# A change to a kernel

A Trainium2 kernel in Tile for eight cores. Each change is traced through the code before it is run; then its result is given, and at the end why.

## The inputs

From the reference program:

~~~python
D_MODEL = 2048
BATCH = 1
SEQ = 256
DEPTH = 1
CHUNK = 64
M_WIDTH = D_MODEL // 2
R_WIDTH = D_MODEL - M_WIDTH
M_HEADS = 4
M_HEAD_DIM = M_WIDTH // M_HEADS
R_BLOCKS = 8
R_BLOCK_DIM = R_WIDTH // R_BLOCKS
CONV_WIDTH = 4
LRU_C = 8.0
N_GROUPS = 4
EXPERTS_PER_GROUP = 8
N_EXPERTS = N_GROUPS * EXPERTS_PER_GROUP
TOP_K = 2
D_EXPERT = D_MODEL // 4
MOE_BLOCK = 128
EPS = 1e-6
IN_SPLITS = [M_WIDTH, M_WIDTH, M_WIDTH, M_WIDTH, M_HEADS, M_HEADS, R_WIDTH, R_WIDTH]
IN_WIDTH = sum(IN_SPLITS)
kernel_name = 'hybrid_mlstm_rglru_hmoe_block'
_first_inputs = setup_float32
_narrow_inputs = setup_float32
~~~

The reference program's inputs, by name, type and shape, before any split over the cores:

~~~text
x: bfloat16 [1, 256, 2048]
c: bfloat16 [1, 2048]
w_ada: bfloat16 [1, 2048, 12288]
b_ada: bfloat16 [1, 12288]
w_in: bfloat16 [1, 2048, 6152]
b_gates: bfloat16 [1, 8]
conv_qk: bfloat16 [1, 4, 2048]
mh_norm_g: bfloat16 [1, 1024]
lru_conv_w: bfloat16 [1, 4, 1024]
lru_conv_b: bfloat16 [1, 1024]
w_lru_a: bfloat16 [1, 8, 128, 128]
b_lru_a: bfloat16 [1, 1024]
w_lru_x: bfloat16 [1, 8, 128, 128]
b_lru_x: bfloat16 [1, 1024]
lru_lambda: bfloat16 [1, 1024]
lru_norm_g: bfloat16 [1, 1024]
w_out: bfloat16 [1, 2048, 2048]
w_group: bfloat16 [1, 2048, 4]
b_group: bfloat16 [1, 4]
w_router: bfloat16 [1, 2048, 32]
b_router: bfloat16 [1, 32]
w_e_gate: bfloat16 [1, 32, 2048, 512]
w_e_up: bfloat16 [1, 32, 2048, 512]
w_e_down: bfloat16 [1, 32, 512, 2048]
final_g: bfloat16 [2048]
~~~

## The kernel

This version passes the check below. Parts that the changes do not touch are left out, as marked.

~~~python
import numpy as np
from contextlib import ExitStack
from concourse import bass, mybir
BF = mybir.dt.bfloat16
F32 = mybir.dt.float32
I32 = mybir.dt.int32
OP = mybir.AluOpType
AF = mybir.ActivationFunctionType
AX = mybir.AxisListType
A4 = ("core_a", "core_b")
A8 = ("core_a", "core_b", "hbm")
ALL = [list(range(8))]
EPS = 1e-6
LN64 = 4.1588830833596715
def input_shard_spec():
    return {
        "mh_norm_g": (None, A4),
        "lru_conv_w": (None, None, A4),
        "lru_conv_b": (None, A4),
        "b_lru_a": (None, A4),
        "b_lru_x": (None, A4),
        "lru_lambda": (None, A4),
# ... lines 23 to 30 left out
def kernel(tc, ins, outs):
    nc = tc.nc
    V, S, G, T, Y = nc.vector, nc.scalar, nc.gpsimd, nc.tensor, nc.sync
    NU = 7
    tab = np.zeros((8, 140), np.float32)
    for r in range(8):
        tab[r, r] = 1.0
# ... lines 38 to 40 left out
        tab[r, 84:108] = 1.0
        tab[r, 108:116] = 128.0
    sel_tab = nc.inline_tensor(tab)
    pid = nc.partition_id()
    h4 = pid // 2
    par = pid % 2
    with tc.sbuf_pool(name="cst", bufs=1) as cst, tc.sbuf_pool(name="wring", bufs=11) as wring, \
            tc.sbuf_pool(name="big", bufs=3) as big, tc.sbuf_pool(name="sm", bufs=2) as sm, \
            tc.psum_pool(name="pa", bufs=4) as pa, tc.psum_pool(name="pb", bufs=4) as pb:
        def bank(pool=pb):
            return pool.tile([128, 512], F32, name="bank")
        def wtile():
            return wring.tile([128, 4096], BF, name="w")
        def bigt(dt=BF):
            return big.tile([128, 4096], BF, name="bigt")
        ag1 = cst.tile([128, 8, 4], F32, name="ag1")
        agh = cst.tile([128, 8, 38], F32, name="agh")
        yall = cst.tile([128, 8, 2, 256], BF, name="yall")
        x1all = cst.tile([128, 8, 2, 256], BF, name="x1all")
        lgall = cst.tile([128, 8, 2, 37], F32, name="lgall")
        rs = yall
        fin = x1all
        fss = cst.tile([128, 8, 2], F32, name="fss")
        stream = []
        def dep(inst, other, sync=False):
            tc.add_manual_dep(inst.ins, other.ins.name, mybir.DependencyInfo(mybir.DependencyClass.Sync if sync else mybir.DependencyClass.NoSync, mybir.DependencyReason.DATA), reason="order")
        def bulk1(out, in_, **kw):
            d = Y.dma_start(out=out, in_=in_, **kw)
            if len(stream) >= 4:
                dep(d, stream[-4], True)
            stream.append(d)
        def bulk(out, in_, split, **kw):
            for q in range(4):
                if split == 1 and out.shape[1] == 2:
                    o, i = out[:, q // 2, (q % 2) * 1024:(q % 2 + 1) * 1024], in_[:, q // 2, (q % 2) * 1024:(q % 2 + 1) * 1024]
                else:
                    w = out.shape[1] // 4
                    o, i = out[:, q * w:(q + 1) * w], in_[:, q * w:(q + 1) * w]
                bulk1(o, i, **kw)
        def table(name, after):
            p = S.preload_act_table_set(name)
            if after is not None:
                dep(p, after)
            return p
        cT = cst.tile([128, 16], BF, name="cT")
        Y.dma_start(out=cT[:], in_=ins["c"][0].rearrange("(p a) -> p a", a=16))
        prow = cst.tile([14, 256], BF, name="prow")
        cq = ins["conv_qk"][0].rearrange("j (g c) -> j g c", g=2)
        Y.dma_start(out=prow[0:4, :], in_=cq[:, 0, bass.ds(h4 * 256, 256)])
        x_sb = big.tile([128, 2, 2048], BF, name="bigt")
# ... lines 91 to 93 left out
        idf = cst.tile([128, 128], F32, name="idf")
        G.memset(idf[:], 0.0)
        G.affine_select(out=idf[:], in_=idf[:], compare_op=OP.not_equal, fill=1.0, base=0, pattern=[[-1, 128]], channel_multiplier=1)
        brow = cst.tile([6, 256], BF, name="brow")
        G.dma_start(out=brow[:], in_=ins["b_ada"][0].rearrange("(s r c) -> s r c", s=6, r=8)[:, bass.ds(pid, 1), :].rearrange("s r c -> s (r c)"))
        G.dma_start(out=prow[4:8, :], in_=cq[:, 1, bass.ds(h4 * 256, 256)])
        for i, n in enumerate(["mh_norm_g", "lru_conv_b", "b_lru_a", "b_lru_x", "lru_lambda", "lru_norm_g"]):
            G.dma_start(out=prow[8 + i:9 + i, :], in_=ins[n][:])
        G.dma_start(out=prow[0:4, :], in_=ins["lru_conv_w"][0], cond=par > 0)
        wav = ins["w_ada"][0].rearrange("(p a) (s r c) -> p a s r c", p=128, s=6, r=8)
        wada = {}
        def load_ada(s):
            t = wtile()
            v = t[:].rearrange("p (a c) -> p a c", c=256)
            bulk(v, wav[:, :, s, bass.ds(pid, 1), :].rearrange("p a r c -> p a (r c)"), 8)
            wada[s] = v
        load_ada(1)
        load_ada(0)
        wr = cst.tile([128, 2, 36], BF, name="wr")
        bg = cst.tile([1, 8], BF, name="bg")
        brt = cst.tile([1, 36], BF, name="brt")
        fgb = cst.tile([128, 256], BF, name="fgb")
        wlr = cst.tile([128, 2, 2, 128], BF, name="wlr")
        oh = cst.tile([128, 140], F32, name="oh")
        xsh = cst.tile([128, 2, 256], BF, name="xsh")
        wiv = ins["w_in"][0].rearrange("(a p) c -> p a c", p=128)
        c0 = par * 4104
        def load_in(c, cond=None):
            t = wtile()
            v = t[:].rearrange("p (a c) -> p a c", c=256)
            kw = {} if cond is None else dict(cond=cond)
            bulk(v, wiv[:, :, bass.ds(c, 256)], 8, **kw)
            return v
# ... lines 127 to 129 left out
        wg = cst.tile([128, 16, 8], BF, name="wg")
        Y.dma_start(out=wg[:], in_=wiv[:, :, 4096:4104])
        G.dma_start(out=oh[:], in_=sel_tab[bass.ds(pid, 1), :].rearrange("o c -> (o c)").partition_broadcast(128))
        G.dma_start(out=bg[:], in_=ins["b_gates"][:])
# ... lines 134 to 138 left out
        G.dma_start(out=wr[:, :, 0:4], in_=ins["w_group"][0].rearrange("(i p) c -> p i c", p=128))
        G.dma_start(out=wr[:, :, 4:36], in_=ins["w_router"][0].rearrange("(i p) c -> p i c", p=128))
        G.dma_start(out=brt[:, 0:4], in_=ins["b_group"][:])
        G.dma_start(out=brt[:, 4:36], in_=ins["b_router"][:])
# ... lines 143 to 150 left out
        wex0 = []
        for k, n_ in enumerate(("w_e_gate", "w_e_up", "w_e_down")):
# ... lines 153 to 159 left out
        idb = cst.tile([128, 128], BF, name="idb")
        V.tensor_copy(idb[:], idf[:])
        onef = cst.tile([128, 128], F32, name="onef")
        V.memset(onef[:], 1.0)
        oneb = cst.tile([128, 256], BF, name="oneb")
        V.memset(oneb[:], 1.0)
        e6 = cst.tile([6, 6, 2], BF, name="e6")
        V.memset(e6[:], 0.0)
        V.tensor_copy(e6[:, :, 0], idf[0:6, 0:6])
        upf = cst.tile([128, 128], F32, name="upf")
        G.affine_select(out=upf[:], in_=onef[:], compare_op=OP.is_ge, fill=0.0, base=0, pattern=[[1, 128]], channel_multiplier=-1)
        sub = cst.tile([128, 128], BF, name="sub")
        G.affine_select(out=sub[:], in_=oneb[:, 0:128], compare_op=OP.is_gt, fill=0.0, base=0, pattern=[[1, 128]], channel_multiplier=-1)
        neg = cst.tile([128, 128], F32, name="neg")
        V.tensor_scalar(neg[:], upf[:], -1e30, 1e30, OP.mult, OP.add)
        e32 = cst.tile([128, 16, 128], BF, name="e32")
        e16 = cst.tile([128, 16], BF, name="e16")
        V.memset(e16[:], 0.0)
        V.tensor_tensor(e16[0:32, :], idf[0:32, 0:16], idf[0:32, 16:32], OP.add)
        G.tensor_copy(e32[:], e16[:].unsqueeze(2).broadcast_to([128, 16, 128]))
        iot = cst.tile([128, 256], BF, name="iot")
        G.iota(iot[:], pattern=[[1, 256]], base=1, channel_multiplier=0, allow_small_or_imprecise_dtypes=True)
        epst = cst.tile([128, 3], F32, name="epst")
# ... lines 183 to 185 left out
        eps = epst[:, 0:1]
        def rsq(out, ssum, scale, tb=None):
            i = S.activation(out, ssum, AF.Ln, bias=eps, scale=scale)
            if tb is not None:
                dep(i, tb)
            return S.activation(out, out, AF.Exp, scale=-0.5)
        with tc.collective(replica_groups=ALL, sems=11, shared_outs=[ag1[:], agh[:], yall[:], x1all[:], lgall[:], fss[:]]) as cc:
            ct = sm.tile([128, 16], F32, name="ct")
# ... lines 194 to 197 left out
            cs = sm.tile([128, 16], F32, name="cs")
            V.tensor_tensor(cs[:], ct[:], cT[:], OP.mult)
            chl = cst.tile([128, 16, 2], BF, name="chl")
            V.tensor_copy(chl[:, :, 0], cs[:])
            V.tensor_tensor(chl[:, :, 1], cs[:], chl[:, :, 0], OP.subtract)
            mod = cst.tile([128, 6, 2], F32, name="mod")
            def adaln(segs, after=None):
                p = bank()
                pv = p[:, 0:24].rearrange("p (s i k) -> p s i k", s=6, i=2)
# ... lines 207 to 216 left out
            ss = cst.tile([128, 3], F32, name="ss")
            rst = cst.tile([128, 2], F32, name="rst")
            sq = big.tile([128, 2, 2048], BF, name="bigt")
# ... lines 220 to 248 left out
            my1 = cst.tile([128, 4], F32, name="my1")
# ... lines 250 to 254 left out
            pc = cst.tile([128, 2, 14], F32, name="pc")
# ... lines 256 to 266 left out
            dg = mx.tile([128, 2, 2, 4, 128], BF, name="dg")
# ... lines 268 to 271 left out
            rawA = mx.tile([128, 2, 259], BF, name="rawA")
            rawB = mx.tile([128, 2, 259], BF, name="rawB")
# ... lines 274 to 284 left out
            ls = cst.tile([128, 2], F32, name="ls")
            lab = sm.tile([128, 2], F32, name="lab")
# ... lines 287 to 291 left out
            dep(lamf, lasth)
            def inproj(w, raw, after, mid=None):
                ps = [bank(pa), bank(pa)]
                for a in range(16):
# ... lines 296 to 304 left out
                return m
            def conv(k, raw, p, after=None):
                for i in range(2):
                    for j in range(4):
                        m = T.matmul(p[:, i * 256:(i + 1) * 256], dg[:, k, i, j, :], raw[:, i, j:j + 256], start=(j == 0), stop=(j == 3))
                        if after is not None:
                            dep(m, after)
                            after = None
                return m
# ... lines 314 to 321 left out
            ysend = cst.tile([128, 2, 256], BF, name="ysend")
            gm = mx.tile([128, 2, 2, 4], F32, name="gm")
            V.tensor_tensor(gm[:].rearrange("p t k c -> p (t k) c"), gp[:, 0:16].rearrange("p (t c) -> p t c", c=4),
                            oh[:, 32:36].unsqueeze(1).broadcast_to([128, 4, 4]), OP.mult)
            gif = mx.tile([128, 2, 2], F32, name="gif")
            V.tensor_reduce(gif[:].rearrange("p t k -> p (t k)"), gm[:].rearrange("p t k c -> p (t k) c"), AX.X, OP.add)
            ig, fg = gif[:, :, 0], gif[:, :, 1]
            lf = mx.tile([128, 2], F32, name="lf")
            ab = mx.tile([128, 2], F32, name="ab")
# ... lines 331 to 336 left out
            lfb = mx.tile([128, 2, 128], F32, name="lfb")
            for t in range(2):
                V.tensor_scalar(lfb[:, t], onef[:], lf[:, t:t + 1], None, OP.mult)
            fp = bank()
            def cums(after):
                dep(T.matmul(fp[:, 0:1], upf[:], lf[:, 0:1], start=True, stop=True), after)
                T.matmul(fp[:, 1:2], onef[:], lf[:, 0:1], start=True, stop=False)
                T.matmul(fp[:, 1:2], upf[:], lf[:, 1:2], start=False, stop=True)
                T.matmul(fp[:, 256:384], lfb[:, 0], upf[:], start=True, stop=True)
                T.matmul(fp[:, 384:512], lfb[:, 0], onef[:], start=True, stop=False)
                return T.matmul(fp[:, 384:512], lfb[:, 1], upf[:], start=False, stop=True)
            m = inproj(wB, rawB, m, cums)
            xr = mx.tile([128, 2, 256], F32, name="xr")
            xrb = mx.tile([128, 2, 256], BF, name="xrb")
# ... lines 351 to 353 left out
            ac = mx.tile([128, 2], F32, name="ac")
            V.tensor_tensor(ac[:], ig, fp[:, 0:2], OP.subtract)
            acb = mx.tile([128, 2], F32, name="acb")
            V.tensor_scalar(acb[:], ac[:], -LN64, None, OP.add)
            dgA = mx.tile([128, 2, 128], F32, name="dgA")
            for t in range(2):
                V.tensor_scalar(dgA[:, t], idf[:], ac[:, t:t + 1], None, OP.mult)
            wrf = cst.tile([128, 2, 36], F32, name="wrf")
            G.tensor_copy(wrf[:], wr[:])
            b8 = cst.tile([1, 36], F32, name="b8")
            G.tensor_scalar(b8[:], brt[:], 0.125, None, OP.mult)
            with tc.If(evn) as cnd:
# ... lines 366 to 368 left out
                zer = mx.tile([128, 256], F32, name="zer")
                V.memset(zer[:], 0.0)
                M = mx.tile([128, 256], F32, name="M")
                V.tensor_tensor_scan(M[:], ap[:, 0:256], zer[:], 0.0, OP.max, OP.max)
                X = mx.tile([128, 3, 128], F32, name="X")
# ... lines 374 to 376 left out
                E = mx.tile([128, 3, 128], F32, name="E")
                dep(S.activation(E[:, 0:2], X[:, 0:2], AF.Exp, bias=acb[:, 0:1], scale=-1.0), tb)
                S.activation(E[:, 2], X[:, 2], AF.Exp, bias=acb[:, 1:2], scale=-1.0)
                emb = mx.tile([128, 256], F32, name="emb")
# ... lines 381 to 385 left out
                for k, p in enumerate((cvA, cvB)):
                    th = mx.tile([128, 512], F32, name=f"th{k}")
                    lastk = S.activation(th[:], p[:], AF.Tanh, scale=0.5)
                    dep(lastk, tb)
                    qt = mx.tile([128, 2, 256], BF, name=f"qk{k}")
# ... lines 391 to 393 left out
                va = mx.tile([128, 2, 256], BF, name="va")
# ... lines 395 to 408 left out
                P = mx.tile([128, 3, 128], BF, name="P")
                V.tensor_tensor(P[:].rearrange("p a c -> p (a c)"), sp[:, 0:384], E[:].rearrange("p a c -> p (a c)"), OP.mult)
                og = mx.tile([128, 2, 256], F32, name="og")
                gh = mx.tile([128, 2], F32, name="gh")
                V.tensor_scalar(gh[:], pc[:, :, 8], 0.5, None, OP.mult)
                def oproj(i, lo, hi, p, after):
                    for a in range(lo, hi):
                        m = T.matmul(p[:, 0:256], wD[:, a, i * 128:(i + 1) * 128], hnT[:, a], start=(a == 0), stop=(a == 15))
                        if after is not None:
                            dep(m, after)
                            after = None
                    return m
# ... lines 421 to 426 left out
                den = mx.tile([128, 256], F32, name="den")
                d2 = mx.tile([128, 256], BF, name="d2")
# ... lines 429 to 434 left out
                nsq = mx.tile([128, 2, 256], BF, name="nsq")
# ... lines 436 to 449 left out
                ng = mx.tile([128, 2, 256], F32, name="nog")
# ... lines 451 to 463 left out
            with cnd.Else():
                hb = mx.tile([128, 2, 2], F32, name="hb")
# ... lines 466 to 468 left out
                for k in range(2):
                    p = bank()
                    tt = mx.tile([128, 2, 256], F32, name=f"tg{k}")
# ... lines 472 to 478 left out
                aa = mx.tile([128, 2, 256], F32, name="og")
# ... lines 480 to 482 left out
                ge = mx.tile([128, 2, 256], F32, name="th0")
                gq = mx.tile([128, 2, 256], F32, name="th1")
                V.scalar_tensor_tensor(gq[:], gr, 0.044715, gr, OP.mult, OP.mult)
                V.scalar_tensor_tensor(gq[:], gq[:], 1.0, gr, OP.add, OP.mult)
                tl_ = mx.tile([128, 2, 256], F32, name="tl")
# ... lines 488 to 504 left out
                ysq = mx.tile([128, 2, 256], BF, name="nsq")
                sp = bank()
                rr = mx.tile([128, 2, 256], F32, name="nog")
# ... lines 508 to 518 left out
            lt = lts.enter_context(tc.sbuf_pool(name="lt", bufs=2, reuse_waits="tile"))
            inc = cc.remote_dma_broadcast_einops(yall[:], ysend[:], remote_sem=cc.sems[1], repeat="R p i c -> S p R i c")
            lastT = adaln([3])
            payh = cst.tile([128, 38], F32, name="payh")
            shb = lt.tile([128, 2, 128], F32, name="shb2", bufs=1)
# ... lines 524 to 533 left out
            sc2 = cst.tile([128, 2], F32, name="sc2")
            V.tensor_scalar(sc2[:], mod[:, 4, :], 1.0, None, OP.add)
            wsc = cst.tile([128, 2, 36], F32, name="wsc")
# ... lines 537 to 539 left out
            xshT = cst.tile([128, 2, 256], F32, name="xshT")
# ... lines 541 to 553 left out
            x1T = cst.tile([128, 2, 256], F32, name="x1T")
            x1b = cst.tile([128, 2, 256], BF, name="x1b")
            sqT = lt.tile([128, 2, 256], F32, name="sqT", bufs=1)
            xsT = lt.tile([128, 2, 256], BF, name="xsT", bufs=1)
            pay = cst.tile([128, 2, 37], F32, name="pay")
# ... lines 559 to 594 left out
            rot = [0]
            def nxt():
                rot[0] += 1
                return P8[5 + rot[0] % 3]
            cc.wait_inc(cc.sems[2], inch, acquire=[agh[:]])
            lb = lt.tile([128, 36], F32, name="lb", bufs=1)
            V.tensor_reduce(lb[:], agh[:, :, 2:38].rearrange("p r c -> p c r"), AX.X, OP.add)
            cc.wait_inc(cc.sems[4], incl, acquire=[lgall[:]])
            lg = lt.tile([128, 2, 37], F32, name="lg", bufs=1)
            V.tensor_reduce(lg[:].rearrange("p t c -> p (t c)"), lgall[:].rearrange("p r t c -> p (t c) r"), AX.X, OP.add)
            r2 = cst.tile([128, 2], F32, name="r2")
            rsq(r2[:], lg[:, :, 36], 1.0 / 2048, tbr)
            L = lt.tile([128, 2, 36], F32, name="L", bufs=1)
            for t in range(2):
                V.scalar_tensor_tensor(L[:, t], lg[:, t, 0:36], r2[:, t:t + 1], lb[:], OP.mult, OP.add)
            gx = lt.tile([128, 2], F32, name="gx", bufs=1)
            V.tensor_reduce(gx[:], L[:, :, 0:4], AX.X, OP.max)
            ge = lt.tile([128, 2, 4], F32, name="gexp", bufs=1)
            V.tensor_tensor(ge[:], L[:, :, 0:4], gx[:].unsqueeze(2).broadcast_to([128, 2, 4]), OP.subtract)
            pen = lt.tile([128, 2, 4], F32, name="pen", bufs=1)
            V.tensor_scalar(pen[:], ge[:], 0.0, -1e30, OP.is_lt, OP.mult)
            S.activation(ge[:], ge[:], AF.Exp)
            Lm = lt.tile([128, 2, 4, 8], F32, name="Lm", bufs=1)
            for t in range(2):
                V.tensor_tensor(Lm[:, t], L[:, t, 4:36].rearrange("p (g e) -> p g e", g=4), pen[:, t].unsqueeze(2).broadcast_to([128, 4, 8]), OP.add)
            m8 = lt.tile([128, 2, 8], F32, name="m8", bufs=1)
            for t in range(2):
                V.max(m8[:, t], Lm[:, t].rearrange("p g e -> p (g e)"))
            sel = lt.tile([128, 2, 32], F32, name="sel", bufs=1)
            selb = lt.tile([128, 2, 32], BF, name="selb", bufs=1)
# ... lines 625 to 633 left out
            psel = lt.tile([128, 2, 32], F32, name="psel", bufs=1)
            V.scalar_tensor_tensor(psel[:].rearrange("p t e -> p (t e)"), pp[:, 0:64], 1.0, sel[:].rearrange("p t e -> p (t e)"), OP.add, OP.mult)
            ps_ = lt.tile([128, 2, NU + 1], F32, name="ps_", bufs=1)
            ws = lt.tile([128, 2, NU + 1], F32, name="ws", bufs=1)
            t8 = lt.tile([128, 2, 8], F32, name="t8", bufs=1)
# ... lines 639 to 641 left out
            Sel = lt.tile([128, NU + 1, 2, 128], BF, name="Sel", bufs=1)
            Wsl = lt.tile([128, NU + 1, 2, 128], BF, name="Wsl", bufs=1)
            def select(j, after=None):
                for t in range(2):
                    i = V.tensor_scalar(Sel[:, j, t], iot[:, 0:128], ps_[:, t, j:j + 1], r2[:, t:t + 1], OP.is_equal, OP.mult)
                    if after is not None:
                        dep(i, after)
                return i
            lsel = select(0)
            cnt = lt.tile([128, 32], F32, name="cnt", bufs=1)
            dep(V.tensor_copy(cnt[:], pp[:, 64:96]), lsel)
            big_ = lt.tile([128, 32], F32, name="big_", bufs=1)
            V.tensor_scalar(big_[:], cnt[:], 128.0, None, OP.is_gt)
            ne = lt.tile([128, 32], F32, name="ne", bufs=1)
            V.scalar_tensor_tensor(ne[:], cnt[:], 0.0, oh[:, 76:108], OP.is_gt, OP.mult)
            V.tensor_tensor(ne[:], ne[:], big_[:], OP.add)
            cum = lt.tile([128, 32], F32, name="cum", bufs=1)
            V.tensor_tensor_scan(cum[:], onef[:, 0:32], ne[:], 0.0, OP.mult, OP.add)
            beg = lt.tile([128, 32], F32, name="beg", bufs=1)
            V.tensor_tensor(beg[:], cum[:], ne[:], OP.subtract)
            q1 = oh[:, 36:36 + NU].unsqueeze(2).broadcast_to([128, NU, 32])
            def perU(a, p=128):
                return a.unsqueeze(1).broadcast_to([p, NU, 32])
            U = lt.tile([128, NU, 32], F32, name="U", bufs=1)
            kk = lt.tile([128, NU, 32], F32, name="kk", bufs=1)
# ... lines 667 to 669 left out
            fi = lt.tile([1, 16], F32, name="fi", bufs=1)
            ci = cst.tile([1, 16], I32, name="ci")
            ti = lt.tile([1, NU, 32], F32, name="ti", bufs=1)
# ... lines 673 to 675 left out
            V.tensor_copy(ci[:, 8:16], fi[:, 8:16])
            V.tensor_scalar(kk[:], kk[:], 1.0, 128.0, OP.subtract, OP.mult)
            V.tensor_tensor(kk[:], kk[:], perU(oh[:, 108:140]), OP.add)
            V.tensor_tensor(kk[:], kk[:], U[:], OP.mult)
            off = lt.tile([128, NU], F32, name="off", bufs=1)
            V.tensor_reduce(off[:], kk[:], AX.X, OP.add)
            tj = lt.tile([1, NU, 32], F32, name="tj", bufs=1)
            V.tensor_tensor(tj[:], U[0:1], perU(cnt[0:1, :], 1), OP.mult)
            V.tensor_reduce(fi[:, 1:1 + NU], tj[:], AX.X, OP.add)
            V.tensor_tensor(fi[:, 1:1 + NU], fi[:, 1:1 + NU], off[0:1, :], OP.subtract)
            tk = lt.tile([1, 8], F32, name="tk", bufs=1)
            V.tensor_tensor(tk[:], cnt[0:1, 0:8], oh[0:1, 0:8], OP.mult)
            V.tensor_reduce(fi[:, 0:1], tk[:], AX.X, OP.add)
            V.tensor_scalar(fi[:, 0:1 + NU], fi[:, 0:1 + NU], 64.0, 128.0, OP.max, OP.min)
            ci2 = cst.tile([1, 16], I32, name="ci2")
            lci2 = V.tensor_copy(ci2[:, 0:1 + NU], fi[:, 0:1 + NU])
            wexu = []
            nuY = Y.value_load(ci[0:1, 15:16], min_val=0, max_val=NU)
            for u in range(NU):
                eid = Y.value_load(ci[0:1, 8 + u:9 + u], min_val=0, max_val=31)
                tl = []
                for k, n_ in enumerate(("w_e_gate", "w_e_up", "w_e_down")):
                    src = ins[n_][0][bass.ds(eid, 1)].rearrange("r a b -> (r a) b")
                    t = wtile()
                    if k < 2:
                        v = t[:].rearrange("p (a f) -> p a f", f=256)
                        bulk(v, src.rearrange("(a p) f -> p a f", p=128)[:, :, bass.ds(par * 256, 256)], 8, cond=nuY > u)
                    else:
                        v = t[:].rearrange("p (a f) -> p a f", f=2048)
                        bulk(v, src.rearrange("(h a p) f -> p h a f", p=128, a=2)[:, bass.ds(par, 1)].rearrange("p h a f -> p (h a) f"), 1, cond=nuY > u)
                    tl.append(v)
                wexu.append(tl)
            nm = lt.tile([128, 2], F32, name="nm", bufs=1)
            V.tensor_scalar(nm[:], m8[:, :, 0], -1.0, None, OP.mult)
            Pe = lt.tile([128, 2, 32], F32, name="Pe", bufs=1)
            es = lt.tile([128, 2], F32, name="es", bufs=1)
            gs = lt.tile([128, 2], F32, name="gs", bufs=1)
# ... lines 713 to 719 left out
            for t in range(2):
                V.tensor_scalar(Pe[:, t], Pe[:, t], es[:, t:t + 1], None, OP.mult)
            cc.wait_inc(cc.sems[3], inc, acquire=[x1all[:]])
            ahl = lt.tile([128, 2, 16], BF, name="ahl", bufs=1)
            av = agh[:, :, 0:2]
            V.tensor_copy(ahl[:, 0].rearrange("p (r i) -> p r i", i=2), av)
            V.tensor_tensor(ahl[:, 1].rearrange("p (r i) -> p r i", i=2), av, ahl[:, 0].rearrange("p (r i) -> p r i", i=2), OP.subtract)
            ptr = nxt()
            T.transpose(ptr[:].bitcast(BF)[0:32, 0:128], ahl[:].rearrange("p h a -> p (h a)"), idb[:])
            sh2T = lt.tile([128, 128], BF, name="sh2T", bufs=1)
            G.memset(sh2T[:], 0.0)
            V.tensor_copy(sh2T[0:32, :], ptr[:].bitcast(BF)[0:32, 0:128])
            acc = lt.tile([128, 2, 2048], BF, name="acc", bufs=1)
            ylast = lt.tile([128, 2048], BF, name="ylast", bufs=1)
            pcl = lt.tile([128, 2, 128], BF, name="pcl", bufs=1)
            regs = {}
            def shape_of(j):
                cv = T.value_load(ci2[0:1, j:j + 1], min_val=64, max_val=128)
                rg = T.shape_register(3 + j % 2)
                regs[j] = (rg, T.move_shape([rg], [[(1, cv)]]))
            def dmm(j, o, l, rr_, **kw):
                if j < 0:
                    return T.matmul(o, l, rr_, **kw)
                rg, mv = regs[j]
                m = T.matmul(o.shape_from_register(rg), l, rr_.shape_from_register(rg), **kw)
                tc.add_manual_dep(m.ins, mv.ins.name, mybir.DependencyInfo(mybir.DependencyClass.NoSync, mybir.DependencyReason.DATA), reason="shape")
                return m
            def evict(o, p, c):
                if c % 2:
                    return V.tensor_copy(o, p[:])
                return S.copy(o, p[:])
            def gather(j):
                xg_t = bigt()
                xg = xg_t[:].rearrange("p (a c) -> p a c", c=256)[:, :, 0:128] if False else xg_t[:, 0:2048].rearrange("p (a c) -> p a c", c=128)
                for g in range(4):
                    p = P8[g % 3]
                    for k in range(4):
                        a = 4 * g + k
                        o = p[:, k * 128:(k + 1) * 128]
                        for t in range(2):
                            dmm(j or -1, o, x1all[:, a // 2, t, a % 2 * 128:(a % 2 + 1) * 128], Sel[:, j, t, :], start=(t == 0), stop=False)
                        dmm(j or -1, o, sh2T[:], e32[:, a, :], start=False, stop=True)
                    if g == 1 and j == 0:
                        shape_of(0)
                    evict(xg_t[:, g * 512:(g + 1) * 512], p, g)
                return xg
            def slotT(j, out):
                pt = nxt()
                for t in range(2):
                    T.transpose(pt[:].bitcast(BF)[:, t * 128:(t + 1) * 128], Wsl[:, j, t, :], idb[:])
                V.tensor_copy(out.rearrange("p t c -> p (t c)"), pt[:].bitcast(BF)[:, 0:256])
            def addacc(pc_, y):
                for c in range(4):
                    for t in range(2):
                        p = nxt()
                        o = acc[:, t, c * 512:(c + 1) * 512]
                        if t:
                            T.matmul(p[:], pc_[:, t, :], y[:, c * 512:(c + 1) * 512], start=True, stop=True)
                            V.tensor_tensor(o, o, p[:], OP.add)
                        else:
                            T.matmul(p[:], idb[:], o, start=True, stop=False)
                            T.matmul(p[:], pc_[:, t, :], y[:, c * 512:(c + 1) * 512], start=False, stop=True)
                            S.copy(o, p[:])
            def expert(j, wg_, nh, wd, prev):
                xg = gather(j)
                if prev:
                    addacc(pcl, ylast)
                hh = lt.tile([128, 4, 128], BF, name="hh")
                for ht in range(nh):
                    p = P8[3 + ht % 2]
                    for k in range(2):
                        for a in range(16):
                            dmm(j, p[:, k * 128:(k + 1) * 128], wg_(k, a)[:, ht * 128:(ht + 1) * 128], xg[:, a, :], start=(a == 0), stop=(a == 15))
                    si = lt.tile([128, 128], F32, name="si")
                    dep(S.activation(si[:], p[:, 0:128], AF.Silu), tbs)
                    V.tensor_tensor(hh[:, ht], si[:], p[:, 128:256], OP.mult)
                slotT(j, pcl[:])
                ps4 = P8[5:8] + P8[0:1]
                for ht in range(nh):
                    for c in range(4):
                        T.matmul(ps4[c][:], hh[:, ht, :], wd(ht)[:, c * 512:(c + 1) * 512], start=(ht == 0), stop=(ht == nh - 1))
                for c in range(4):
                    evict(ylast[:, c * 512:(c + 1) * 512], ps4[c], c)
            G.memset(acc[:], 0.0)
            for t in range(2):
                tm = lt.tile([128, NU, 32], F32, name="tm", bufs=2)
                dep(V.tensor_tensor(tm[:], U[:], perU(psel[:, t, :]), OP.mult), lci2)
                V.tensor_reduce(ps_[:, t, 1:1 + NU], tm[:], AX.X, OP.add)
                V.tensor_tensor(ps_[:, t, 1:1 + NU], ps_[:, t, 1:1 + NU], off[:], OP.subtract)
            for t in range(2):
                tw = lt.tile([128, NU, 32], F32, name="tm", bufs=2)
                V.tensor_tensor(tw[:], U[:], perU(Pe[:, t, :]), OP.mult)
                V.tensor_reduce(ws[:, t, 1:1 + NU], tw[:], AX.X, OP.add)
            V.tensor_tensor(t8[:], Pe[:, :, 0:8], oh8, OP.mult)
            V.tensor_reduce(ws[:, :, 0:1], t8[:], AX.X, OP.add)
            def wsel(j):
                for t in range(2):
                    V.tensor_scalar(Wsl[:, j, t], iot[:, 0:128], ps_[:, t, j:j + 1], ws[:, t, j:j + 1], OP.is_equal, OP.mult)
            wsel(0)
            for j in range(1, NU + 1):
                select(j)
                wsel(j)
            nact = nc.values_load(ci[0:1, 15:16], min_val=0, max_val=NU)
            expert(0, lambda k, a: wex0[2 * k + a // 8][:, a % 8], 4, lambda ht: wex0[4 + ht // 2][:, ht % 2], False)
            for u in range(NU):
                wu = wexu[u]
                with tc.If(nact > u):
                    shape_of(u + 1)
                    expert(u + 1, lambda k, a: wu[k][:, a], 2, lambda ht: wu[2][:, ht], True)
            snd_t = bigt()
            incr = []
            for t in range(2):
                ps4 = P8[1:5] if t == 0 else P8[5:8] + P8[0:1]
                for c in range(4):
                    p = ps4[c]
                    T.matmul(p[:], idb[:], acc[:, t, c * 512:(c + 1) * 512], start=True, stop=False)
                    T.matmul(p[:], pcl[:, t, :], ylast[:, c * 512:(c + 1) * 512], start=False, stop=True)
# ... lines 837 to 839 left out
            x1 = lt.tile([128, 2, 256], F32, name="x1", bufs=1)
            g2b = lt.tile([128, 256], F32, name="g2b", bufs=1)
# ... lines 842 to 847 left out
            for i in range(2):
                dgt = lt.tile([128, 128], F32, name="shb")
# ... lines 850 to 852 left out
            zb = cst.tile([128, 2, 256], BF, name="zb")
            zs = cst.tile([128, 2], F32, name="zs")
            ob = big.tile([128, 2, 2048], BF, name="bigt")
            ov = outs[0][0].rearrange("(t p) c -> p t c", p=128)
            incs = []
            for t in range(2):
# ... lines 859 to 862 left out
                z = lt.tile([128, 256], F32, name="z")
                V.tensor_tensor(z[:], p[:, 0:256], g2b[:], OP.mult)
                V.tensor_tensor(z[:], z[:], x1[:, t], OP.add)
                dmp = lt.tile([128, 256], F32, name="dmp")
# ... lines 867 to 871 left out
            for t in range(2):
                inc, inc2 = incs[t]
                cc.wait_inc(cc.sems[9 + t], inc2, acquire=[fss[:, :, t:t + 1]])
                fs = lt.tile([128, 1], F32, name="fs")
                V.tensor_reduce(fs[:], fss[:, :, t], AX.X, OP.add)
                fr = lt.tile([128, 1], F32, name="fr")
# ... lines 878 to 885 left out
~~~

## The check

Each version is built for the chip and then run in the instruction-level simulator with its race detector on. The run must end, and the outputs must be finite and agree with the reference within bounds. A version can fail by a data race, a semaphore race, a deadlock, NaN or inf, wrong values, a read of memory that it has not written, or a refusal by the build. The simulator fills memory that was never written with NaN and refuses most reads of bytes that still belong to an earlier tile. Tile gives a tile its slot at its first write; tiles of one tag take their slots in the order in which the code first writes them, while other ready work may be reordered; a deadlock over slots is found when the kernel is built.

## Change 1, to the kernel above

~~~diff
--- before.py
+++ after.py
@@ -31,15 +31,17 @@
 def kernel(tc, ins, outs):
     nc = tc.nc
     V, S, G, T, Y = nc.vector, nc.scalar, nc.gpsimd, nc.tensor, nc.sync
-    NU = 7
-    tab = np.zeros((8, 140), np.float32)
+    NU = 6
+    NF = 12
+    tab = np.zeros((8, 172), np.float32)
     for r in range(8):
         tab[r, r] = 1.0
         tab[r, 32 + r // 2] = 1.0
         tab[r, 36:36 + NU] = [4 * u + r // 2 + 1 for u in range(NU)]
         tab[r, 44:76] = range(32)
-        tab[r, 84:108] = 1.0
-        tab[r, 108:116] = 128.0
+        tab[r, 76 + NF:108] = 1.0
+        tab[r, 108:108 + NF] = 128.0
+        tab[r, 140 + 8 + r // 2] = 1.0
     sel_tab = nc.inline_tensor(tab)
     pid = nc.partition_id()
     h4 = pid // 2
@@ -114,7 +116,7 @@
         brt = cst.tile([1, 36], BF, name="brt")
         fgb = cst.tile([128, 256], BF, name="fgb")
         wlr = cst.tile([128, 2, 2, 128], BF, name="wlr")
-        oh = cst.tile([128, 140], F32, name="oh")
+        oh = cst.tile([128, 172], F32, name="oh")
         xsh = cst.tile([128, 2, 256], BF, name="xsh")
         wiv = ins["w_in"][0].rearrange("(a p) c -> p a c", p=128)
         c0 = par * 4104
@@ -157,6 +159,21 @@
                 v = t[:].rearrange("p (a f) -> p a f", a=n)
                 bulk(v, src[:, q * n:(q + 1) * n, :], n // 2)
                 wex0.append(v)
+        def load_half(e, cond=None):
+            kw = {} if cond is None else dict(cond=cond)
+            tl = []
+            for k, n_ in enumerate(("w_e_gate", "w_e_up", "w_e_down")):
+                src = ins[n_][0][bass.ds(e, 1)].rearrange("r a b -> (r a) b")
+                t = wtile()
+                if k < 2:
+                    v = t[:].rearrange("p (a f) -> p a f", f=256)
+                    bulk(v, src.rearrange("(a p) f -> p a f", p=128)[:, :, bass.ds(par * 256, 256)], 8, **kw)
+                else:
+                    v = t[:].rearrange("p (a f) -> p a f", f=2048)
+                    bulk(v, src.rearrange("(h a p) f -> p h a f", p=128, a=2)[:, bass.ds(par, 1)].rearrange("p h a f -> p (h a) f"), 1, **kw)
+                tl.append(v)
+            return tl
+        wex1 = load_half(h4 + 8)
         idb = cst.tile([128, 128], BF, name="idb")
         V.tensor_copy(idb[:], idf[:])
         onef = cst.tile([128, 128], F32, name="onef")
@@ -172,11 +189,6 @@
         G.affine_select(out=sub[:], in_=oneb[:, 0:128], compare_op=OP.is_gt, fill=0.0, base=0, pattern=[[1, 128]], channel_multiplier=-1)
         neg = cst.tile([128, 128], F32, name="neg")
         V.tensor_scalar(neg[:], upf[:], -1e30, 1e30, OP.mult, OP.add)
-        e32 = cst.tile([128, 16, 128], BF, name="e32")
-        e16 = cst.tile([128, 16], BF, name="e16")
-        V.memset(e16[:], 0.0)
-        V.tensor_tensor(e16[0:32, :], idf[0:32, 0:16], idf[0:32, 16:32], OP.add)
-        G.tensor_copy(e32[:], e16[:].unsqueeze(2).broadcast_to([128, 16, 128]))
         iot = cst.tile([128, 256], BF, name="iot")
         G.iota(iot[:], pattern=[[1, 256]], base=1, channel_multiplier=0, allow_small_or_imprecise_dtypes=True)
         epst = cst.tile([128, 3], F32, name="epst")
@@ -633,14 +645,14 @@
             T.matmul(pp[:, 64:96], oneb[:, 0:128], selb[:, 1], start=False, stop=True)
             psel = lt.tile([128, 2, 32], F32, name="psel", bufs=1)
             V.scalar_tensor_tensor(psel[:].rearrange("p t e -> p (t e)"), pp[:, 0:64], 1.0, sel[:].rearrange("p t e -> p (t e)"), OP.add, OP.mult)
-            ps_ = lt.tile([128, 2, NU + 1], F32, name="ps_", bufs=1)
-            ws = lt.tile([128, 2, NU + 1], F32, name="ws", bufs=1)
+            ps_ = lt.tile([128, 2, NU + 2], F32, name="ps_", bufs=1)
+            ws = lt.tile([128, 2, NU + 2], F32, name="ws", bufs=1)
             t8 = lt.tile([128, 2, 8], F32, name="t8", bufs=1)
             oh8 = oh[:, 0:8].unsqueeze(1).broadcast_to([128, 2, 8])
             V.tensor_tensor(t8[:], psel[:, :, 0:8], oh8, OP.mult)
             V.tensor_reduce(ps_[:, :, 0:1], t8[:], AX.X, OP.add)
-            Sel = lt.tile([128, NU + 1, 2, 128], BF, name="Sel", bufs=1)
-            Wsl = lt.tile([128, NU + 1, 2, 128], BF, name="Wsl", bufs=1)
+            Sel = lt.tile([128, NU + 2, 2, 128], BF, name="Sel", bufs=1)
+            Wsl = lt.tile([128, NU + 2, 2, 128], BF, name="Wsl", bufs=1)
             def select(j, after=None):
                 for t in range(2):
                     i = V.tensor_scalar(Sel[:, j, t], iot[:, 0:128], ps_[:, t, j:j + 1], r2[:, t:t + 1], OP.is_equal, OP.mult)
@@ -648,10 +660,22 @@
                         dep(i, after)
                 return i
             lsel = select(0)
+            t32 = lt.tile([128, 2, 32], F32, name="t32", bufs=1)
+            oh32 = oh[:, 140:172].unsqueeze(1).broadcast_to([128, 2, 32])
             cnt = lt.tile([128, 32], F32, name="cnt", bufs=1)
             dep(V.tensor_copy(cnt[:], pp[:, 64:96]), lsel)
+            fi = lt.tile([1, 16], F32, name="fi", bufs=1)
+            tk = lt.tile([1, 2, 32], F32, name="tk", bufs=1)
+            ohF = [oh[:, 0:32], oh[:, 140:172]]
+            for j in range(2):
+                V.tensor_tensor(tk[:, j], cnt[0:1], ohF[j][0:1], OP.mult)
+            V.tensor_reduce(fi[:, 0:2], tk[:], AX.X, OP.add)
+            V.tensor_scalar(fi[:, 0:2], fi[:, 0:2], 64.0, 128.0, OP.max, OP.min)
+            ci0 = cst.tile([1, 2], I32, name="ci0")
+            lci0 = V.tensor_copy(ci0[:], fi[:, 0:2])
             big_ = lt.tile([128, 32], F32, name="big_", bufs=1)
-            V.tensor_scalar(big_[:], cnt[:], 128.0, None, OP.is_gt)
+            i = V.tensor_scalar(big_[:], cnt[:], 128.0, None, OP.is_gt)
+            dep(i, lci0)
             ne = lt.tile([128, 32], F32, name="ne", bufs=1)
             V.scalar_tensor_tensor(ne[:], cnt[:], 0.0, oh[:, 76:108], OP.is_gt, OP.mult)
             V.tensor_tensor(ne[:], ne[:], big_[:], OP.add)
@@ -667,44 +691,30 @@
             V.tensor_tensor(U[:], perU(cum[:]), q1, OP.is_ge)
             V.tensor_tensor(kk[:], q1, perU(beg[:]), OP.subtract)
             V.scalar_tensor_tensor(U[:], kk[:], 0.0, U[:], OP.is_gt, OP.mult)
-            fi = lt.tile([1, 16], F32, name="fi", bufs=1)
             ci = cst.tile([1, 16], I32, name="ci")
             ti = lt.tile([1, NU, 32], F32, name="ti", bufs=1)
             V.tensor_tensor(ti[:], U[0:1], perU(oh[0:1, 44:76], 1), OP.mult)
             V.tensor_reduce(fi[:, 8:8 + NU], ti[:], AX.X, OP.add)
             V.tensor_reduce(fi[:, 15:16], U[0:1].rearrange("p u e -> p (u e)"), AX.X, OP.add)
-            V.tensor_copy(ci[:, 8:16], fi[:, 8:16])
-            V.tensor_scalar(kk[:], kk[:], 1.0, 128.0, OP.subtract, OP.mult)
+            lci = V.tensor_copy(ci[:, 8:16], fi[:, 8:16])
+            i = V.tensor_scalar(kk[:], kk[:], 1.0, 128.0, OP.subtract, OP.mult)
+            dep(i, lci)
             V.tensor_tensor(kk[:], kk[:], perU(oh[:, 108:140]), OP.add)
             V.tensor_tensor(kk[:], kk[:], U[:], OP.mult)
             off = lt.tile([128, NU], F32, name="off", bufs=1)
             V.tensor_reduce(off[:], kk[:], AX.X, OP.add)
             tj = lt.tile([1, NU, 32], F32, name="tj", bufs=1)
             V.tensor_tensor(tj[:], U[0:1], perU(cnt[0:1, :], 1), OP.mult)
-            V.tensor_reduce(fi[:, 1:1 + NU], tj[:], AX.X, OP.add)
-            V.tensor_tensor(fi[:, 1:1 + NU], fi[:, 1:1 + NU], off[0:1, :], OP.subtract)
-            tk = lt.tile([1, 8], F32, name="tk", bufs=1)
-            V.tensor_tensor(tk[:], cnt[0:1, 0:8], oh[0:1, 0:8], OP.mult)
-            V.tensor_reduce(fi[:, 0:1], tk[:], AX.X, OP.add)
-            V.tensor_scalar(fi[:, 0:1 + NU], fi[:, 0:1 + NU], 64.0, 128.0, OP.max, OP.min)
-            ci2 = cst.tile([1, 16], I32, name="ci2")
-            lci2 = V.tensor_copy(ci2[:, 0:1 + NU], fi[:, 0:1 + NU])
+            V.tensor_reduce(fi[:, 2:2 + NU], tj[:], AX.X, OP.add)
+            V.tensor_tensor(fi[:, 2:2 + NU], fi[:, 2:2 + NU], off[0:1, :], OP.subtract)
+            V.tensor_scalar(fi[:, 2:2 + NU], fi[:, 2:2 + NU], 64.0, 128.0, OP.max, OP.min)
+            ci2 = cst.tile([1, NU], I32, name="ci2")
+            lci2 = V.tensor_copy(ci2[:], fi[:, 2:2 + NU])
             wexu = []
             nuY = Y.value_load(ci[0:1, 15:16], min_val=0, max_val=NU)
             for u in range(NU):
                 eid = Y.value_load(ci[0:1, 8 + u:9 + u], min_val=0, max_val=31)
-                tl = []
-                for k, n_ in enumerate(("w_e_gate", "w_e_up", "w_e_down")):
-                    src = ins[n_][0][bass.ds(eid, 1)].rearrange("r a b -> (r a) b")
-                    t = wtile()
-                    if k < 2:
-                        v = t[:].rearrange("p (a f) -> p a f", f=256)
-                        bulk(v, src.rearrange("(a p) f -> p a f", p=128)[:, :, bass.ds(par * 256, 256)], 8, cond=nuY > u)
-                    else:
-                        v = t[:].rearrange("p (a f) -> p a f", f=2048)
-                        bulk(v, src.rearrange("(h a p) f -> p h a f", p=128, a=2)[:, bass.ds(par, 1)].rearrange("p h a f -> p (h a) f"), 1, cond=nuY > u)
-                    tl.append(v)
-                wexu.append(tl)
+                wexu.append(load_half(eid, nuY > u))
             nm = lt.tile([128, 2], F32, name="nm", bufs=1)
             V.tensor_scalar(nm[:], m8[:, :, 0], -1.0, None, OP.mult)
             Pe = lt.tile([128, 2, 32], F32, name="Pe", bufs=1)
@@ -720,21 +730,13 @@
             for t in range(2):
                 V.tensor_scalar(Pe[:, t], Pe[:, t], es[:, t:t + 1], None, OP.mult)
             cc.wait_inc(cc.sems[3], inc, acquire=[x1all[:]])
-            ahl = lt.tile([128, 2, 16], BF, name="ahl", bufs=1)
-            av = agh[:, :, 0:2]
-            V.tensor_copy(ahl[:, 0].rearrange("p (r i) -> p r i", i=2), av)
-            V.tensor_tensor(ahl[:, 1].rearrange("p (r i) -> p r i", i=2), av, ahl[:, 0].rearrange("p (r i) -> p r i", i=2), OP.subtract)
-            ptr = nxt()
-            T.transpose(ptr[:].bitcast(BF)[0:32, 0:128], ahl[:].rearrange("p h a -> p (h a)"), idb[:])
-            sh2T = lt.tile([128, 128], BF, name="sh2T", bufs=1)
-            G.memset(sh2T[:], 0.0)
-            V.tensor_copy(sh2T[0:32, :], ptr[:].bitcast(BF)[0:32, 0:128])
             acc = lt.tile([128, 2, 2048], BF, name="acc", bufs=1)
-            ylast = lt.tile([128, 2048], BF, name="ylast", bufs=1)
-            pcl = lt.tile([128, 2, 128], BF, name="pcl", bufs=1)
+            yl = lt.tile([128, 2, 2048], BF, name="yl", bufs=1)
+            pcl = lt.tile([128, 2, 2, 128], BF, name="pcl", bufs=1)
             regs = {}
             def shape_of(j):
-                cv = T.value_load(ci2[0:1, j:j + 1], min_val=64, max_val=128)
+                src = ci0[0:1, j:j + 1] if j < 2 else ci2[0:1, j - 2:j - 1]
+                cv = T.value_load(src, min_val=64, max_val=128)
                 rg = T.shape_register(3 + j % 2)
                 regs[j] = (rg, T.move_shape([rg], [[(1, cv)]]))
             def dmm(j, o, l, rr_, **kw):
@@ -750,40 +752,45 @@
                 return S.copy(o, p[:])
             def gather(j):
                 xg_t = bigt()
-                xg = xg_t[:].rearrange("p (a c) -> p a c", c=256)[:, :, 0:128] if False else xg_t[:, 0:2048].rearrange("p (a c) -> p a c", c=128)
+                xg = xg_t[:, 0:2048].rearrange("p (a c) -> p a c", c=128)
                 for g in range(4):
                     p = P8[g % 3]
                     for k in range(4):
                         a = 4 * g + k
-                        o = p[:, k * 128:(k + 1) * 128]
                         for t in range(2):
-                            dmm(j or -1, o, x1all[:, a // 2, t, a % 2 * 128:(a % 2 + 1) * 128], Sel[:, j, t, :], start=(t == 0), stop=False)
-                        dmm(j or -1, o, sh2T[:], e32[:, a, :], start=False, stop=True)
+                            dmm(j or -1, p[:, k * 128:(k + 1) * 128], x1all[:, a // 2, t, a % 2 * 128:(a % 2 + 1) * 128], Sel[:, j, t, :], start=(t == 0), stop=(t == 1))
                     if g == 1 and j == 0:
                         shape_of(0)
-                    evict(xg_t[:, g * 512:(g + 1) * 512], p, g)
-                return xg
+                        shape_of(1)
+                    bias = agh[:, 2 * g:2 * g + 2, 0:2]
+                    if g % 2 == 0:
+                        last = V.tensor_tensor(xg[:, 4 * g:4 * g + 4].rearrange("p (r i) c -> p r i c", i=2), p[:].rearrange("p (r i c) -> p r i c", i=2, c=128),
+                                               bias.unsqueeze(3).broadcast_to([128, 2, 2, 128]), OP.add)
+                    else:
+                        for k in range(4):
+                            S.activation(xg[:, 4 * g + k], p[:, k * 128:(k + 1) * 128], AF.Identity, bias=agh[:, 2 * g + k // 2, k % 2:k % 2 + 1])
+                return xg, last
             def slotT(j, out):
                 pt = nxt()
                 for t in range(2):
                     T.transpose(pt[:].bitcast(BF)[:, t * 128:(t + 1) * 128], Wsl[:, j, t, :], idb[:])
                 V.tensor_copy(out.rearrange("p t c -> p (t c)"), pt[:].bitcast(BF)[:, 0:256])
-            def addacc(pc_, y):
+            def addacc():
                 for c in range(4):
                     for t in range(2):
                         p = nxt()
                         o = acc[:, t, c * 512:(c + 1) * 512]
-                        if t:
-                            T.matmul(p[:], pc_[:, t, :], y[:, c * 512:(c + 1) * 512], start=True, stop=True)
-                            V.tensor_tensor(o, o, p[:], OP.add)
-                        else:
-                            T.matmul(p[:], idb[:], o, start=True, stop=False)
-                            T.matmul(p[:], pc_[:, t, :], y[:, c * 512:(c + 1) * 512], start=False, stop=True)
-                            S.copy(o, p[:])
-            def expert(j, wg_, nh, wd, prev):
-                xg = gather(j)
-                if prev:
-                    addacc(pcl, ylast)
+                        for b in range(2):
+                            T.matmul(p[:], pcl[:, b, t, :], yl[:, b, c * 512:(c + 1) * 512], start=(b == 0), stop=(b == 1))
+                        V.tensor_tensor(o, o, p[:], OP.add)
+                G.memset(pcl[:], 0.0)
+            def expert(j, wg_, nh, wd):
+                xg, last = gather(j)
+                if j >= 2 and j % 2 == 0:
+                    addacc()
+                if j + 1 < NU + 2:
+                    select(j + 1, last)
+                    wsel(j + 1)
                 hh = lt.tile([128, 4, 128], BF, name="hh")
                 for ht in range(nh):
                     p = P8[3 + ht % 2]
@@ -793,39 +800,44 @@
                     si = lt.tile([128, 128], F32, name="si")
                     dep(S.activation(si[:], p[:, 0:128], AF.Silu), tbs)
                     V.tensor_tensor(hh[:, ht], si[:], p[:, 128:256], OP.mult)
-                slotT(j, pcl[:])
+                slotT(j, pcl[:, j % 2])
                 ps4 = P8[5:8] + P8[0:1]
                 for ht in range(nh):
                     for c in range(4):
                         T.matmul(ps4[c][:], hh[:, ht, :], wd(ht)[:, c * 512:(c + 1) * 512], start=(ht == 0), stop=(ht == nh - 1))
                 for c in range(4):
-                    evict(ylast[:, c * 512:(c + 1) * 512], ps4[c], c)
+                    evict(yl[:, j % 2, c * 512:(c + 1) * 512], ps4[c], c)
+                return last
             G.memset(acc[:], 0.0)
-            for t in range(2):
-                tm = lt.tile([128, NU, 32], F32, name="tm", bufs=2)
-                dep(V.tensor_tensor(tm[:], U[:], perU(psel[:, t, :]), OP.mult), lci2)
-                V.tensor_reduce(ps_[:, t, 1:1 + NU], tm[:], AX.X, OP.add)
-                V.tensor_tensor(ps_[:, t, 1:1 + NU], ps_[:, t, 1:1 + NU], off[:], OP.subtract)
-            for t in range(2):
-                tw = lt.tile([128, NU, 32], F32, name="tm", bufs=2)
-                V.tensor_tensor(tw[:], U[:], perU(Pe[:, t, :]), OP.mult)
-                V.tensor_reduce(ws[:, t, 1:1 + NU], tw[:], AX.X, OP.add)
+            V.tensor_tensor(t32[:], psel[:], oh32, OP.mult)
+            V.tensor_reduce(ps_[:, :, 1:2], t32[:], AX.X, OP.add)
             V.tensor_tensor(t8[:], Pe[:, :, 0:8], oh8, OP.mult)
             V.tensor_reduce(ws[:, :, 0:1], t8[:], AX.X, OP.add)
+            V.tensor_tensor(t32[:], Pe[:], oh32, OP.mult)
+            V.tensor_reduce(ws[:, :, 1:2], t32[:], AX.X, OP.add)
             def wsel(j):
                 for t in range(2):
                     V.tensor_scalar(Wsl[:, j, t], iot[:, 0:128], ps_[:, t, j:j + 1], ws[:, t, j:j + 1], OP.is_equal, OP.mult)
             wsel(0)
-            for j in range(1, NU + 1):
-                select(j)
-                wsel(j)
             nact = nc.values_load(ci[0:1, 15:16], min_val=0, max_val=NU)
-            expert(0, lambda k, a: wex0[2 * k + a // 8][:, a % 8], 4, lambda ht: wex0[4 + ht // 2][:, ht % 2], False)
+            last = expert(0, lambda k, a: wex0[2 * k + a // 8][:, a % 8], 4, lambda ht: wex0[4 + ht // 2][:, ht % 2])
+            for t in range(2):
+                tm = lt.tile([128, NU, 32], F32, name="tm", bufs=2)
+                i = V.tensor_tensor(tm[:], U[:], perU(psel[:, t, :]), OP.mult)
+                dep(i, lci2)
+                dep(i, last)
+                V.tensor_reduce(ps_[:, t, 2:2 + NU], tm[:], AX.X, OP.add)
+                V.tensor_tensor(ps_[:, t, 2:2 + NU], ps_[:, t, 2:2 + NU], off[:], OP.subtract)
+            for t in range(2):
+                tw = lt.tile([128, NU, 32], F32, name="tm", bufs=2)
+                V.tensor_tensor(tw[:], U[:], perU(Pe[:, t, :]), OP.mult)
+                V.tensor_reduce(ws[:, t, 2:2 + NU], tw[:], AX.X, OP.add)
+            expert(1, lambda k, a: wex1[k][:, a], 2, lambda ht: wex1[2][:, ht])
             for u in range(NU):
                 wu = wexu[u]
                 with tc.If(nact > u):
-                    shape_of(u + 1)
-                    expert(u + 1, lambda k, a: wu[k][:, a], 2, lambda ht: wu[2][:, ht], True)
+                    shape_of(u + 2)
+                    expert(u + 2, lambda k, a: wu[k][:, a], 2, lambda ht: wu[2][:, ht])
             snd_t = bigt()
             incr = []
             for t in range(2):
@@ -833,7 +845,8 @@
                 for c in range(4):
                     p = ps4[c]
                     T.matmul(p[:], idb[:], acc[:, t, c * 512:(c + 1) * 512], start=True, stop=False)
-                    T.matmul(p[:], pcl[:, t, :], ylast[:, c * 512:(c + 1) * 512], start=False, stop=True)
+                    for b in range(2):
+                        T.matmul(p[:], pcl[:, b, t, :], yl[:, b, c * 512:(c + 1) * 512], start=False, stop=(b == 1))
                     evict(snd_t[:, t * 2048 + c * 512:t * 2048 + (c + 1) * 512], p, c)
                 incr.append(cc.remote_dma_broadcast_einops(rs[:, :, t, :], snd_t[:, t * 2048:(t + 1) * 2048], remote_sem=cc.sems[5 + t], rearrange="R p (S c) -> S p R c"))
             tbf = table("natural_log_exp_and_others", None)
~~~

### Trace

**Step 1. The hunks.**
- Hunk 1: `NU = 6`, `NF = 12`, `tab` is 172 wide, the non-fixed mask starts at 76+12, and a one-hot goes at 140+8+r//2.
- Hunk 2: `oh` is 172 wide.
- Hunk 3: `load_half`, and `wex1 = load_half(h4 + 8)`, which is three more `w` tiles in `wring` (11 slots).
- Hunk 4: `e32` and `e16` removed.
- Hunk 5: `ps_`, `ws`, `Sel`, `Wsl` sized NU+2 = 8, the same as 7+1.
- Hunk 6: `t32`, `oh32`, `tk`, `ci0` new; `fi` moved up.
- Hunk 7: `fi` layout changed, `ci2` is [1, 6], weight loads go through `load_half`.
- Hunk 8: `ahl`, `sh2T` removed; `yl` and `pcl` have two halves; `shape_of` reads `ci0` or `ci2`.
- Hunk 9: `gather` adds the bias while evicting; `addacc` takes two experts; select and wsel move inside `expert`.
- Hunk 10: `slotT` and `evict` go by j % 2; fixed expert 1 is added; unit j is u+2.
- Hunk 11: the final sum has three matmuls per bank.

**Step 2. Table columns.** For r = 5: column 5 = 1, column 34 = 1, columns 36..41 = 4u+3, columns 44..75 = 0..31, columns 88..107 = 1, columns 108..119 = 128, column 150 = 1. No two ranges overlap, since 36+6 = 42 < 44 and 108+32 = 140. `oh[:, 140:172]` has its one at index 10, and `h4 + 8` for pid 5 is 2+8 = 10. The mask and the loaded expert agree.

**Step 3. Are 24 units enough?** The units are 4·6 = 24. Non-fixed experts number 20, each costing at most one unit plus one when its count exceeds 128. There are 256 tokens with two picks, so 512 picks; four experts over 128 need 516, so at most three do. The maximum is 23 ≤ 24. Fixed experts enter `ne` through `big_` only, and their 128 offset begins the overflow at slot 129. This is sufficient.

**Step 4. Slots of `w`.** `wex1` takes three slots after `wex0`'s six, so two remain for the first dynamic unit. Could the loads deadlock? The third dynamic tile waits for a slot released by an earlier reader or by expert 0 or 1, whose weights precede it on the Y queue. Neither expert reads a dynamic tile. Some earlier `w` loads are left out, so the complete order cannot be formed; the printed lines show no cycle.

**Step 5. The `fi` row, element by element.** `fi = lt.tile([1, 16], ...)` has elements 0..15. The writers are:
- `V.tensor_reduce(fi[:, 0:2], tk[:], ...)` and its clamp: elements 0, 1.
- `V.tensor_reduce(fi[:, 8:8 + NU], ti[:], ...)`: with NU = 6 this is 8..13.
- `V.tensor_reduce(fi[:, 15:16], ...)`: element 15.
- `V.tensor_reduce(fi[:, 2:2 + NU], tj[:], ...)`, the subtraction and the clamp: elements 2..7, and after the copy discussed next.

The reader is `lci = V.tensor_copy(ci[:, 8:16], fi[:, 8:16])`, which covers elements 8..15. Who writes element 14? With NU = 7 the second writer covered 8:15 and reached it; with NU = 6 it stops at 13. No memset of `fi` exists, and the span from the creation of `fi` to this copy is completely printed in the diff and its neighbouring context, `ne`, `cum`, `beg`, `U` and `kk` included. Element 14, bytes 56..59 of partition 0, is therefore read without ever having been written.

**Step 6. Could the gap be harmless?** `ci[0:1, 14:15]` is used by no one: the loads of `eid` take 8+u for u = 0..5, that is 8..13, and `nuY` and `nact` take 15. So no output depends on it. Yet the copy itself reads the bytes. `fi` lives in pool `lt`, opened late through `lts.enter_context`, after the `mx` work. Its bytes are either fresh, hence NaN, or the remains of an earlier tile. Either way the copy reads memory this tile never received, and it is executed unconditionally on every core, outside any `If`.

**Step 7. `ci0`, `ci2` and the other new rows.** `tk[:, 0]` and `tk[:, 1]` are both written before the reduce over `tk[:]`. `ci0` receives two elements from `fi[:, 0:2]`; `ci2` receives six from `fi[:, 2:8]`. `shape_of(2)` reads `ci2[0:1, 0:1]` and `shape_of(7)` reads 5:6. These are complete.

**Step 8. Selection order.** `ps_` column 1 is written before expert 0, which calls `select(1, last)` and `wsel(1)`. Columns 2..7 are written after expert 0, and expert 1 calls `select(2)`. Expert 7 skips the call since 8 < 8 is false. `nact > u` is monotone in u, so Sel[:, u+2] always has its producer when needed. `wsel` is defined before the first call of `expert`. All closed.

**Step 9. `pcl` and `yl`.** Experts 0 and 1 fill halves 0 and 1; expert 2 runs `addacc()` over both, zeroes `pcl`, and later fills half 0 again. If expert 3 does not run, half 1 of `pcl` is zero and `yl` half 1 still holds finite data of expert 1, so the final sum adds nothing twice. At j = 3 no `addacc` runs, and at j = 4 both halves are again live. The arithmetic holds.

**Step 10. Gather on PSUM.** Each 128-column group has `start=(t == 0)`, `stop=(t == 1)`. A start clears written-bits over the whole bank, as the Trainium skill's PSUM page states, but the previous group has already finished, so nothing is lost. Banks P8[0..2] are written in full by expert 0's gather before shaped outputs leave tails. Even groups are read by VectorE with a single PSUM tensor input, odd ones by ScalarE with a [128, 1] bias; `agh` index 2g+k//2, k%2 matches a = 4g+k. These operands are legal.

**Step 11. Space.** `yl` adds 4096 bytes, `pcl` 512, `oh` 128 and small rows a little; `e32` gives back 4096, with `e16`, `ahl` and `sh2T` also gone. The growth is small.

**Step 12. Weighing.** The one certain fault is the copy of `fi[:, 8:16]` with element 14 unwritten, met on every schedule before the dynamic weight loads. It should be reported as a read of unwritten or stale memory. A report as NaN in the copy is the nearest alternative; a pass needs the check to overlook that one element.

Verdict before the run: it reads memory that it has not written, or goes out of bounds (chance of passing: 7 in 100).

### Result

The version read memory that it had not written, or went out of bounds.

~~~text
concourse.bass_interp.WorkerFailure: Worker process crashed during simulation: 1 (exit code 1), 2 (exit code 1), 3 (exit code 1), 4 (exit code 1), 5 (exit code 1), 6 (exit code 1), 7 (exit code 1)
Worker 1 raised RuntimeError: Attempt to read data for sbuf tensor fi_1179 (id: 138) accessed memory that's potentially conflicting with
- X_668 (line 385, id: 85)
(The other workers' errors are in this exception's `raised`, and on stderr.)
~~~

## Trying a fix

Step 5 found this fault: element 14 of `fi` has no writer when `lci` copies elements 8 to 15. Worker 1's message names `fi_1179`, whose bytes may still be those of `X_668` from line 385. A repair can write that element first; one memset of `fi` covers the whole row.

~~~diff
--- before.py
+++ after.py
@@ -666,4 +666,5 @@
             dep(V.tensor_copy(cnt[:], pp[:, 64:96]), lsel)
             fi = lt.tile([1, 16], F32, name="fi", bufs=1)
+            V.memset(fi[:], 0.0)
             tk = lt.tile([1, 2, 32], F32, name="tk", bufs=1)
             ohF = [oh[:, 0:32], oh[:, 140:172]]
~~~

The memset becomes the first write of `fi` and covers all 16 elements, so the slot waits for the end of `X` and the copy reads only bytes that belong to `fi`. Elements 0 to 13 and 15 are overwritten with the same values as before, and element 14 is loaded by nobody. No space is added. The remaining risk is a fault after this point, in the new gather, selection or final sum, which the crash hid; the printed lines show none. Chance of passing: 85 in 100.

The patched version passed the check.

The run confirms that writing element 14 before the copy ends the refusal, and that nothing which the crash had hidden fails the check; the patched version was not run on a chip. The patch cures the unwritten read. It keeps the whole change and adds one VectorE instruction. Copying only elements 8 to 13 and 15, the ones that are loaded later, would be another place to mend.

## Why change 1 failed

The rule that decides it comes from the statement of the check and from the message: most reads of bytes that still belong to an earlier tile are refused, and this copy is one of them. Before the change `NU = 7` protected the copy, since the reduce into `fi[:, 8:8 + NU]` reached element 14. On a chip no result would change (not run), because no load takes that element of `ci`.

The trace in hindsight. The forecast of the failure was right. Step 5 decided it, and it holds. Step 1 has one slip: it lists `tk` as new, but the kernel before the change already had a `tk` of [1, 8], which the change moves up and widens.

For worker 1, the result settles step 6's open choice between fresh bytes and an earlier tile's remains in favour of the latter. It also settles step 4 for the build: simulation began, so the build found no slot deadlock. The pass of the patched version supports steps 8 to 10 in the simulator only.

To carry over. When a loop constant such as `NU` shrinks, recount each fixed-range read such as `fi[:, 8:16]` against writers whose ranges depend on that constant; an element that nobody uses still fails the check if it is copied unwritten.
